# A change to a kernel

A Trainium2 kernel in raw Bass. Each change is traced through the code before it is run; then its result is given, and at the end why.

## The inputs

From the reference program:

~~~python
D_MODEL = 1024
BATCH = 1
SEQ = 512
DEPTH = 1
CTX_LEN = 256
GRID_W = 64
EPS = 1e-6
CHUNK = 128
A_GROUPS = 8
A_WIDTH = 1024
A_GROUP_DIM = A_WIDTH // A_GROUPS
N_HEADS = 16
N_KV_HEADS = 4
HEAD_DIM = 64
B_WIDTH = N_HEADS * HEAD_DIM
KV_WIDTH = N_KV_HEADS * HEAD_DIM
WINDOW = 128
BLOCK = 128
ROPE_BASE = 10000.0
N_EXPERTS = 16
CAPACITY_FACTOR = 2
D_EXPERT = 2048
OFF_U = 0
OFF_VA = OFF_U + A_WIDTH
OFF_Q = OFF_VA + A_WIDTH
OFF_K = OFF_Q + B_WIDTH
OFF_VB = OFF_K + KV_WIDTH
OFF_GATE = OFF_VB + KV_WIDTH
IN_COLS = OFF_GATE + 2 * D_MODEL
N_META = 16
N_DIR = 2
RWKV_HEADS = 8
RWKV_WIDTH = RWKV_HEADS * HEAD_DIM
DECAY_LORA = 64
ICL_LORA = 64
GATE_LORA = 160
LNX_EPS = 64e-5
ATTN_Q_HEADS = 8
ATTN_KV_HEADS = 2
ATTN_GROUP = ATTN_Q_HEADS // ATTN_KV_HEADS
ATTN_Q_WIDTH = ATTN_Q_HEADS * HEAD_DIM
ATTN_KV_WIDTH = ATTN_KV_HEADS * HEAD_DIM
Q_BLOCK = 128
ROPE_THETA = 10000.0
AXIS_DIM = HEAD_DIM // 2
AXIS_FREQS = AXIS_DIM // 2
D_FF = 4 * D_MODEL
NORM_EPS = 1e-6
def setup_inputs(seed=0):
    out = dict(first_inputs(seed))
    for name, value in second_inputs(seed + 1).items():
        if name != "x":
            out[name + "_2"] = value
    for name, value in third_inputs(seed + 2).items():
        if name != "x":
            out[name + "_3"] = value
    return out
def setup_inputs(seed=0):
    import zlib
    import numpy as np
    out = dict(_drawn_inputs(seed))
    spreads = {}
    factors = {'norm1_g': 2.829,
     'b_merge_gate': 8.0,
     'gmlp_ln_g': 4.497,
     'gmlp_ln_b': 8.0,
     'b_spatial': 8.0,
     'attn_sink': 64.0,
     'norm2_g': 3.139,
     'k_norm_g_2': 2.892,
     'pre_norm_3': 8.0,
     'post_norm_3': 8.0,
     'even_conv_b_3': 64.0,
     'ret_gn_3': 200.0,
     'q_a_norm_3': 8.0,
     'kv_a_norm_3': 8.0}
    for name, (base, spread) in spreads.items():
        noise = np.random.default_rng([zlib.crc32(name.encode()), seed]).standard_normal(out[name].shape)
        drawn = base * np.exp(spread * noise) if base else spread * noise
        out[name] = __import__('jax').numpy.asarray(drawn.astype(out[name].dtype))
    for name, factor in factors.items():
        out[name] = (out[name] * factor).astype(out[name].dtype)
    return out
~~~

## The kernel

This version passes the check below. Parts that the changes do not touch are left out, as marked.

~~~python
from contextlib import ExitStack, contextmanager
import numpy as np
import concourse.bass as bass
from concourse import mybir
ALU = mybir.AluOpType
ACT = mybir.ActivationFunctionType
AX = mybir.AxisListType
F32 = mybir.dt.float32
I32 = mybir.dt.int32
P = 128
D = 1024
KC = D // P
SEQ = 512
# ... lines 14 to 16 left out
SLOTS = 4
# ... lines 18 to 54 left out
    before = np.where(a[None] >= a[:, None], 0, neg)
    after = np.where(a[None] <= a[:, None], 0, neg)
# ... lines 57 to 60 left out
    before = [p < f, p > f]
# ... lines 62 to 84 left out
    at, where = 0, {}
# ... lines 86 to 97 left out
        self.sem, self.base, self.sent = sem, 0, 0
    def add(self, by):
        self.sent += by
        return by
    def at(self, n):
        return self.base + n
    def close(self):
        self.base += self.sent
        self.sent = 0
class Chain:
    def __init__(self, engine, count):
        self.engine, self.count = engine, count
    def __call__(self, ins):
        ins.then_inc(self.count.sem, self.count.add(1))
        self.engine.wait_ge(self.count.sem, self.count.at(self.count.sent))
# ... lines 113 to 119 left out
        self.slab = [self.slabs[:, i * self.slab_cols:(i + 1) * self.slab_cols] for i in range(7)]
# ... lines 121 to 126 left out
        self.small = sb("small", [P, 64])
        self.work = sb("work", [P, 2300])
        self.psum = ctx.enter_context(nc.psum_tensor("banks", [P, BANKS * 512], F32))
# ... lines 130 to 140 left out
        self.dve_step, self.act_step, self.pool_step = count("dve_step"), count("act_step"), count("pool_step")
# ... lines 142 to 165 left out
        self.tiles, self.named, self.issued, self.done = [], {}, 0, 0
# ... lines 167 to 170 left out
    def c(self, area, name, rows=slice(0, P)):
# ... lines 172 to 174 left out
    def col(self, name, i, rows=slice(0, P)):
        at = self.pcols[name] + i
        return self.param[rows, at:at + 1]
    def use_params(self, which, at=0):
        first = at
# ... lines 180 to 209 left out
        self.slot, self.turn, self.before, last, turns = [], [], [], {}, [0] * slots
# ... lines 211 to 245 left out
class DenseStage:
    def __init__(self, core, jobs, banks=range(BANKS), before=(), lanes=(), loads=(), pool_too=False):
        self.pool_too, self.later = pool_too, 0
        self.core, self.banks, self.before, self.lanes, self.loads = core, list(banks), before, lanes, loads
        self.ready = {}
        self.emptied = {"act": core.read_act, "dve": core.read_dve}
        self.work, self.units, self.first = [], [], {}
        count, full, nb = {"act": 0, "dve": 0}, 0, len(self.banks)
# ... lines 254 to 272 left out
    def after(self, name, i, other, j, by=1):
        self.ready[self.first[name] + i] = [lambda pe, k: self.wait_evicted(pe, other, j + by * k)]
    def wait_evicted(self, engine, name, i):
        unit = self.units[self.first[name] + i]
        sem = self.emptied[unit["by"]]
        engine.wait_ge(sem.sem, sem.at(unit["nth"]))
    def tensor(self, pe):
        core = self.core
        at = 0
        for group, gs in self.work:
            kcs = sum(kc for _, _, kc, _ in group)
            for n, kk0, kc, cw in group:
                core.weight_ready(pe, n)
                w = core.ring_tile(n)
                for i, u in enumerate(gs):
                    out = u["bank"][0:u["m"], 0:u["nn"]]
                    if kk0 == 0 and u["old"]:
                        freed = self.emptied[u["old"]["by"]]
                        pe.wait_ge(freed.sem, freed.at(u["old"]["nth"]))
# ... lines 292 to 304 left out
    def evictions(self, which, engine):
        core = self.core
        for group, gs in self.work:
            for t in range(len(group)):
                for u in gs:
                    if t == len(group) - 1:
# ... lines 311 to 315 left out
                            u["evict"](which, u["bank"][0:u["m"], 0:u["nn"]]).then_inc(self.emptied[which].sem, self.emptied[which].add(1))
                        if u["post"] and u["post"][0] == which:
# ... lines 318 to 323 stand in the diff
                pass
        later = self.later if name == "dve" else 0
        lanes = [(skip + later, (step for side in sides for step in side.steps(name, engine))) for skip, sides in self.lanes]
        for i, _ in enumerate(main):
            for skip, lane in lanes:
                if i >= skip:
                    next(lane, None)
        for _, lane in lanes:
            for _ in lane:
                pass
    def run(self):
        core = self.core
        with core.stage() as block:
            @block.tensor
            def _(pe):
                self.woven("pe", pe, self.tensor(pe))
            @block.sync
            def _(sp):
                for dst, src in self.loads:
                    sp.dma_start(dst, src).then_inc(core.loaded.sem, core.loaded.add(16))
                core.done = self.last_tile + 1
                core.issue_weights(sp, core.done)
                if self.transfers:
                    self.transfers(sp)
                if self.loads:
                    sp.wait_ge(core.loaded.sem, core.loaded.at(16 * len(self.loads)))
            @block.scalar
            def _(act):
                self.woven("act", act, self.evictions("act", act))
            @block.vector
            def _(dve):
                self.woven("dve", dve, self.evictions("dve", dve))
# ... lines 356 to 362 stand in the diff
    def pe(self, pe):
        return iter(())
    act = dve = pool = pe
    def ready(self, pe, k):
# ... lines 367 to 371 left out
            def _(sp):
                ahead(sp)
        @block.tensor
        def _(pe):
            for side in sides:
                for _ in side.steps("pe", pe):
                    pass
        @block.scalar
        def _(act):
            for side in sides:
                for _ in side.steps("act", act):
                    pass
        @block.vector
        def _(dve):
            for side in sides:
                for _ in side.steps("dve", dve):
                    pass
def units_of(x, tokens, read, by="act", post=None, first=0):
    def groups_for(c0, cw):
        for c in range(0, cw, P):
            m = min(P, cw - c)
            for t0, t1 in splits_of(tokens):
                ch = first + (c0 + c) // P
                yield (m, t1 - t0, lambda w, k, kk, c=c, m=m, t0=t0, t1=t1: (w[:, k, c:c + m], x(kk)[:, t0:t1]), by,
                       lambda eng, ps, ch=ch, t0=t0, t1=t1: read(eng, ps, ch, t0, t1),
                       post and (post[0], lambda eng, ch=ch, t0=t0, t1=t1: post[1](eng, ch, t0, t1)))
    return groups_for
# ... lines 399 to 402 left out
class Norm(Side):
    def __init__(self, core, sems, x, kc, tokens, squares, out, gain, n, eps=1e-6, shift=None, square=None, post=None, banks=(0, 2, 6),
                 keep=None, root_at=32):
        self.parted = False
        self.core, self.s, self.x, self.kc, self.tokens, self.squares, self.out = core, core.side[sems], x, kc, tokens, squares, out
        self.gain, self.n, self.eps, self.shift, self.square, self.post = gain, n, eps, shift, square, post
        self.wide = min(4, kc) if kc != 3 else 2
        bank = lambda i: core.psum[:, 512 * i:]
        self.part, self.sums, self.spread = bank(banks[0])[:, 0:tokens], bank(banks[1]), bank(banks[2])[:, 0:tokens]
# ... lines 412 to 414 left out
        sem = self.s["shifted" if self.shift else "chunk"]
# ... lines 416 to 425 left out
    def pe_sums(self, pe):
        core, s, mm, tokens = self.core, self.s, self.core.nc.tensor.matmul, self.tokens
        g, rows = self.wide, slice(0, 32 * self.wide)
# ... lines 429 to 438 left out
        pe.wait_ge(s["kept"].sem, s["kept"].at(1))
        for i, (t0, m) in enumerate(token_tiles(tokens)):
# ... lines 441 to 444 left out
        core, s, mm, tokens = self.core, self.s, self.core.nc.tensor.matmul, self.tokens
        if not self.parted:
            pe.wait_ge(s["inverse"].sem, s["inverse"].at(1))
        for i, (t0, m) in enumerate(token_tiles(tokens)):
# ... lines 449 to 453 left out
        core, s, nc, tokens = self.core, self.s, self.core.nc, self.tokens
# ... lines 455 to 458 left out
        rows = slice(0, 32 * self.wide)
        act.wait_ge(s["summed"].sem, s["summed"].at(1))
        nc.scalar.copy(self.keep[rows], self.part[rows]).then_inc(s["kept"].sem, s["kept"].add(1))
# ... lines 462 to 464 left out
        ins = root(core, self.root[:, 0:full], self.sums[:, 0:full], self.n, self.eps)
# ... lines 466 to 480 left out
        core, s, nc, tokens = self.core, self.s, self.core.nc, self.tokens
# ... lines 482 to 489 left out
        ins = nc.vector.reciprocal(self.root[:, 0:full], self.root[:, 0:full])
# ... lines 491 to 503 left out
                self.post(k).then_inc(s["step"].sem, s["step"].add(1))
# ... lines 505 to 543 left out
        self.pe, self.act, self.dve, self.ready = norm.pe_spread, norm.act_shift, norm.dve_scale, norm.ready
class TwoNorms(Side):
    def __init__(self, core, sems, x, squares, gain_squared, gain, out, keeps, root, meta=None):
        self.core, self.s, self.x, self.squares, self.gain_squared, self.gain, self.out = core, core.side[sems], x, squares, gain_squared, gain, out
        self.keeps, self.meta = keeps, meta
        self.part, self.sums, self.second = core.bank[0:2], core.bank[2], core.bank[3]
        self.first, self.both, self.spread_meta = core.bank[5], core.bank[7], core.bank[6][:, SEQ - META:SEQ]
# ... lines 551 to 554 left out
        core, s, mm = self.core, self.s, self.core.nc.tensor.matmul
# ... lines 556 to 567 left out
        for i, kept in enumerate(("kept", "shifted")):
# ... lines 569 to 581 left out
        core, s, nc = self.core, self.s, self.core.nc
        act.wait_ge(s["summed"].sem, s["summed"].at(1))
        nc.scalar.copy(self.keeps[0], self.part[0]).then_inc(s["kept"].sem, s["kept"].add(1))
# ... lines 585 to 593 left out
        step = Chain(dve, s["step"])
# ... lines 595 to 630 left out
        self.core, self.s, self.x, self.gain, self.out = core, core.side[sems], x, gain, out
# ... lines 632 to 636 left out
        core, s, mm, ident = self.core, self.s, self.core.nc.tensor.matmul, self.core.c("common", "ident")
# ... lines 638 to 650 left out
    def __init__(self, core, sems, x, chunks, tokens, squares, keep, sel, pick, per, n, eps, gain, out, banks, root, first=None,
                 after=None, scale=None, floor=None):
        self.after, self.scale, self.floor = after, scale, floor
        self.core, self.s, self.x, self.chunks, self.tokens, self.squares, self.keep = core, core.side[sems], x, chunks, tokens, squares, keep
# ... lines 655 to 657 left out
        self.part, self.sums, self.spread = bank(banks[0])[:, 0:tokens], bank(banks[1]), [bank(b)[:, 0:tokens] for b in banks[2:]]
        self.first = first
        tiles = token_tiles(tokens)
        self.col = lambda t, c: (t * chunks + c) * per
    def pe(self, pe):
        core, s, mm, tokens, per = self.core, self.s, self.core.nc.tensor.matmul, self.tokens, self.per
        for i, cs in enumerate(self.groups):
            if i:
                pe.wait_ge(s["kept"].sem, s["kept"].at(i))
# ... lines 667 to 673 left out
            pe.wait_ge(s["kept"].sem, s["kept"].at(i + 1))
# ... lines 675 to 696 left out
        core, s, nc, tokens = self.core, self.s, self.core.nc, self.tokens
# ... lines 698 to 706 left out
            nc.scalar.copy(self.keep[rows], self.part[rows]).then_inc(s["kept"].sem, s["kept"].add(1))
# ... lines 708 to 711 left out
        ins = root(core, self.root[:, 0:self.col(full, 0)], self.sums[:, 0:self.col(full, 0)], self.n, self.eps)
# ... lines 713 to 719 left out
        core, s, nc, tokens = self.core, self.s, self.core.nc, self.tokens
        for _ in self.groups:
# ... lines 722 to 842 left out
def token_groups(x, tokens, c, cw, read, by, c0=0):
    for t in range(0, tokens, P):
        m = min(P, tokens - t)
        yield (m, cw, lambda w, k, kk, t=t, m=m: (x[:, kk, t:t + m], w[:, k, c:c + cw]), by,
               lambda eng, ps, t=t // P: read(eng, ps, t, c0))
# ... lines 848 to 856 left out
def load(core, pairs):
    with core.stage() as block:
        @block.sync
        def _(sp):
            for dst, src in pairs:
                sp.dma_start(dst, src).then_inc(core.loaded.sem, core.loaded.add(16))
            core.issue_weights(sp, core.done)
            sp.wait_ge(core.loaded.sem, core.loaded.at(16 * len(pairs)))
class At:
    def __init__(self, tensor, at):
        self.tensor, self.at = tensor, at
# ... lines 868 to 874 stand in the diff
    stat = [core.small[:, 8 * i:8 * i + 8] for i in range(2)]
    one_pass = dv == 64
    s_ready, s_read, m_ready, e_ready, n_ready, t_ready, t_read, o_ready, o_read = (
        core.att[k] for k in ("s_ready", "s_read", "m_ready", "e_ready", "n_ready", "t_ready", "t_read", "o_ready", "o_read"))
    score = [core.psum[:, 1024 * h:1024 * (h + 1)] for h in range(2)]
    turned, result = core.psum[:, 4 * 512:7 * 512], core.bank[7]
# ... lines 881 to 886 stand in the diff
                m, heads = pairs[i][0], pairs[i][1]
                if i >= 1:
# ... lines 889 to 1229 left out
        def _(sp):
            for dst, src in pairs:
                sp.dma_start(dst, src).then_inc(core.loaded.sem, core.loaded.add(16))
            core.issue_weights(sp, 0)
            core.issue_weights(sp, 2)
            landed_at["context"] = at_context.at(at_context.add(16))
            sp.dma_start(ctx_x, dram["ctx"]).then_inc(at_context.sem, 16)
            landed_at["tables"] = at_tables.at(at_tables.add(16))
            sp.dma_start(core.area[:, 0:width], dram["first"]).then_inc(at_tables.sem, 16)
            core.done = 4
            core.issue_weights(sp, 4)
# ... lines 1241 to 1271 left out
        def _(act):
            def rows(i):
                act.wait_ge(core.weight_used.sem, i + 1)
                nc.scalar.copy(rows_a[:, i, :], core.bank[3 + i % 3][:, :]).then_inc(core.ada["rows"].sem, core.ada["rows"].add(1))
            loaded(act, 3)
            act.wait_ge(core.ada["cleared"].sem, core.ada["cleared"].at(1))
            nc.scalar.activation(silu_c[:, :, 0:2], cols("cc", 0, 16).rearrange("p (k j) -> p k j", j=2),
                                 ACT.Silu).then_inc(core.ada["silu"].sem, core.ada["silu"].add(1))
            of_x = norm_x.act_sums(act)
            next(of_x)
            next(of_x)
            for i in range(4):
                rows(i)
# ... lines 1285 to 1380 left out
        def _(dve):
            step = Chain(dve, core.dve_step)
            step(nc.vector.tensor_tensor(core.mod[:, 16:48, :], core.bank[5][:, 0:64].rearrange("p (j i) -> p j i", i=2),
                                         bada[:, 16:48].unsqueeze(2).broadcast_to([P, 32, 2]), ALU.add))
            nc.vector.scalar_tensor_tensor(out=core.gains[:, 16:24], in0=core.mod[:, 32:40, 0], scalar=1.0, in1=cols("g2", 0, 8),
                                           op0=ALU.add, op1=ALU.mult)
# ... lines 1387 to 1412 left out
    def gated(dve, p):
        return nc.vector.tensor_tensor(both(merged, p), raw[p % 2], both(ga, p), ALU.mult)
    def joined(dve, p):
        step(nc.vector.tensor_tensor(raw[p % 2], raw[p % 2], both(gb, p), ALU.mult))
        return nc.vector.tensor_tensor(both(merged, p), both(merged, p), raw[p % 2], ALU.add)
# ... lines 1418 to 1607 left out
        def _(sp):
            for dst, src in ahead_of:
                sp.dma_start(dst, src).then_inc(core.loaded.sem, core.loaded.add(16))
            core.done = n0 + EXPERTS * EXPERT_TILES
            core.issue_weights(sp, core.done)
            sp.wait_ge(core.loaded.sem, core.loaded.at(16 * len(ahead_of)))
# ... lines 1614 to 1770 left out
            def add(i):
                for ch in range(KC):
                    dve.wait_ge(moe["comb_full"].sem, moe["comb_full"].at(KC * i + ch + 1))
                    if i >= 1:
                        dve.wait_ge(moe["added"].sem, moe["added"].at(KC * (i - 1) + ch + 1))
                    nc.vector.scalar_tensor_tensor(out=x[:, ch, :], in0=CB[ch % 2][:, :], scalar=core.mod[:, 40 + ch, 0:1], in1=x[:, ch, :],
                                                   op0=ALU.mult, op1=ALU.add).then_inc(moe["added"].sem, moe["added"].add(1))
# ... lines 1778 to 1871 left out
def second_block(core):
# ... lines 1873 to 1986 left out
    outputs = HeadNorm(core, 3, y, 4, T, S5[:, 4:8], core.rstd[:, :], core.c("common", "halves32"), core.c("common", "pick8"), 2, 64, 64e-5,
                       lambda c: core.col("lnx_g", c), y, (3, 5, 6), small[:, 0:50],
                       first=lambda act, c: act.wait_ge(centred.s["chunk"].sem, centred.s["chunk"].at(c + 1)), after=gated_output)
# ... lines 1990 to 2002 left out
    turned.first = lambda pe, c: pe.wait_ge(normed.s["chunk"].sem, normed.s["chunk"].at(5))
    free, pair_of = Carve(spare[:, :, :].rearrange("p k c -> p (k c)")), lambda t, c: t[:, c:c + 2, :]
    scratch = Carve(core.work[:, T:])
    input_sums = [*(free(2 * T) for _ in range(3)), core.slab[2][:, 6 * T:8 * T]]
    in_halves = lambda k, a, b: H[:, 4 * k:4 * k + 4, a:b]
    q2 = SevenProducts(core, "q2", in_halves, T, input_sums, scratch, lambda p: pair_of(q, 2 * p), plain=False, sums_of="q2")
    sums_of_h = HalfSums(q2, core.dve_step, lambda dve: dve.wait_ge(again.s["chunk"].sem, again.s["chunk"].at(KC)))
    DenseStage(core, [("kv2", kv_groups)], banks=range(5), before=[again], lanes=[(0, [sums_of_h])]).run()
    def gate(name, to, i, **how):
# ... lines 2012 to 2015 left out
    for name, to, i in (("gb2", gb, 1), ("ga2", ga, 1), ("gb2", gb, 0), ("ga2", ga, 0)):
        scratch = Carve(core.work[:, T:])
        gates.append(gate(name, to, i, plain=False, sums_of=q2))
    for part in gates[2:]:
        part.place_free = lambda engine, p: engine.wait_ge(outputs.s["step"].sem, outputs.s["step"].at(2 * 4))
    SevenStage(core, [q2, *gates], banks=(0, 1, 2), lanes=[(0, [centred, outputs, normed, turned, Idle(2), other])]).run()
    pairs = []
    for j in range(4):
        kv = j // 2
        for t0 in range(0, T, P):
            mq = min(P, T - t0)
            heads = []
            for h in range(2):
                rows = slice(64 * h, 64 * h + 64)
                keys = k if h == kv else ks
                query = q[rows, j, t0:t0 + mq]
                segs = [([(query, keys[rows, 0, 0:SEQ])], 0, SEQ), ([(query, keys[rows, 0, SEQ:T])], SEQ, META)]
# ... lines 2033 to 2050 stand in the diff
        nc.scalar.activation(to, to, ACT.Relu).then_inc(core.act_step.sem, core.act_step.add(1))
        act.wait_ge(core.act_step.sem, core.act_step.at(core.act_step.sent))
        return nc.scalar.activation(to, to, ACT.Square)
# ... lines 2054 to 2058 left out
    normed = Norm(core, 0, X, KC, T, S3, H, lambda c: core.col("ffn_g", c), D)
    flat = Carve(spare[:, :, :].rearrange("p k c -> p (k c)"))
    normed_h = core.side[0]["chunk"]
    up = SevenProducts(core, "ff1", lambda k, a, b: H[:, 4 * k:4 * k + 4, a:b], T, core.slab[6], flat, lambda p: hidden[:, 2 * p:2 * p + 2, :],
                       relu_squared, ready=lambda dve: dve.wait_ge(normed_h.sem, normed_h.at(KC)))
    ring4 = spare[:, :, :].rearrange("p k c -> p (k c)")[:, 0:15 * T // 2].rearrange("p (k t) -> p k t", k=15)
    down = DeepProducts(core, "ff2", hidden, T, X, S6, H, ring4, core.rstd[:, 0:T // 2], Carve(core.work), up)
    SevenStage(core, [up, down], before=[normed], loads=loads, lanes=[(10, [Angles(core, 1, where, core.work[:, SEQ:2 * SEQ], len(loads))])]).run()
# ... lines 2067 to 2073 stand in the diff
        for part in parts:
            done = part.follow(done, uses, [core.bank[b] for b in banks])
# ... lines 2076 to 2081 stand in the diff
class SevenProducts:
# ... lines 2083 to 2089 stand in the diff
        self.next_sums, self.sums_made = None, False
        self.gate, self.late, self.hands_on, self.place_free = None, None, False, lambda engine, p: None
        self.ready = ready or (lambda dve: None)
        self.x_ready = x_ready or (lambda pe, k: None)
        self.halves = [(0, tokens // 2), (tokens // 2, tokens)]
        self.pairs = []
        for _, cw, group in core.named[name]:
# ... lines 2097 to 2099 left out
            for c in range(0, cw, 2 * wide):
                A = [[w[:, h * k:h * k + h, c + wide * i:c + wide * i + wide] for k in range(2)] for i in range(2)]
# ... lines 2102 to 2112 left out
    def sums_before(self, other):
        self.next_sums, other.sums_made = other, True
# ... lines 2115 to 2118 left out
    def gated(self, dve, p):
        if p < 0 and self.late:
            self.late.gated(dve, self.late.count + p)
        elif p >= 0:
            self.after(dve, "rows", p + 1)
            self.gate(dve, p)
# ... lines 2125 to 2139 left out
    def after(self, engine, name, n):
        s = self.core.seven[name]
        engine.wait_ge(s.sem, s.at(self.base[name] + n))
    def done(self, ins, name):
        s = self.core.seven[name]
        ins.then_inc(s.sem, s.add(1))
    def product_done(self, engine, p, which):
        n, _, final, _ = self.pairs[p]
        if which == 3 and final:
            engine.wait_ge(self.core.weight_used.sem, n + 1)
        else:
            before = sum(7 - pair[2] for pair in self.pairs[self.plain:p])
            self.after(engine, "product", before + self.ORDER.index(which) + 1)
    def pair_done(self, engine, p):
        if self.post:
            self.after(engine, "rows", p + 1)
        elif p < self.plain:
            self.after(engine, "plain_read", 4)
        else:
            self.after(engine, "out12", p - self.plain + 1)
# ... lines 2160 to 2225 left out
    def act(self, act):
        core, nc = self.core, self.core.nc
        if self.plain:
            for at, (i, j) in enumerate(((0, 0), (1, 0), (0, 1), (1, 1))):
                if self.pairs[0][2] and at == 3:
                    act.wait_ge(core.weight_used.sem, self.pairs[0][0] + 1)
# ... lines 2232 to 2263 left out
        if self.behind:
            for p in range(self.count - 2, self.count):
                self.after(act, "rows", p + 1)
                self.behind(act, p)
    def prepare(self, dve, p):
# ... lines 2269 to 2275 stand in the diff
        self.ready(dve)
        tt(T3, B[1][1], B[0][1], ALU.subtract)
        yield
# ... lines 2279 to 2283 left out
    def dve(self, dve):
        core, nc = self.core, self.core.nc
        tt = nc.vector.tensor_tensor
        if not self.sums_of and not self.sums_made:
# ... lines 2288 to 2294 stand in the diff
        for p in range(self.plain, self.count):
# ... lines 2296 to 2307 stand in the diff
                self.gated(dve, p - 2)
            self.place_free(dve, p)
# ... lines 2310 to 2314 left out
            self.after(dve, "u2", nth)
            self.done(tt(u3, bank(7), u2, ALU.add), "u3")
            self.after(dve, "u3", nth)
# ... lines 2318 to 2332 stand in the diff
            self.done(tt(self.to(p, 0, 1), bank(3), u2, ALU.add), "out12")
            next(next_sums, None)
# ... lines 2335 to 2342 left out
class DeepProducts:
    def __init__(self, core, name, x, tokens, out, T3, T2, T4, T4_last, scratch, up):
# ... lines 2345 to 2355 left out
        for q, (_, _, group) in enumerate(core.named[name]):
            for t, (tile, _, _, _) in enumerate(group):
                w = core.deep_tile(tile, 16)
                A = [[w[:, 8 * k:8 * k + 8, P * i:P * i + P] for k in range(2)] for i in range(2)]
# ... lines 2360 to 2366 left out
    def product_done(self, engine, i, which):
        if which == 3:
            engine.wait_ge(self.core.weight_used.sem, self.tiles[i][2] + 1)
        else:
            s = self.core.deep["product"]
            engine.wait_ge(s.sem, s.at(6 * i + self.order(i).index(which) + 1))
# ... lines 2373 to 2376 left out
    def pe(self, pe, before):
        core, s, mm = self.core, self.core.deep, self.core.nc.tensor.matmul
        after = lambda name, n: pe.wait_ge(s[name].sem, s[name].at(n))
# ... lines 2380 to 2491 left out
class Carve:
    def __init__(self, region):
        self.region, self.at = region, 0
    def __call__(self, n):
        self.at += n
        assert self.at <= self.region.shape[1]
        return self.region[:, self.at - n:self.at]
# ... lines 2499 to 2537 left out
    def col(self, name):
        return self.core.col(name, self.m)
TILE_STEPS = 13
LEVELS = (2, 4, 8, 16, 32)
TO_ACT, TO_DVE, ACT_READ, DVE_READ, MASKED = len(LEVELS) + 2, len(LEVELS) + 1, len(LEVELS) + 3, len(LEVELS) + 3, len(LEVELS) + 1
# ... lines 2543 to 2644 left out
    def pool(self, pool):
        w, p, nc, r, T = self.w, self.p, self.core.nc, self.core.rwkv, TOK2
        self.place_free("pool", pool)
        nc.gpsimd.memset(w.Vp[:, T:WIDE], 0.0)
        for d in range(2):
            ins = nc.gpsimd.memset(w.BK[:, d, :, T:WIDE], 0.0)
        ins.then_inc(r["padded"].sem, r["padded"].add(1))
        for _ in range(PRE_STEPS):
            yield
# ... lines 2654 to 2710 left out
def recurrence(core, pieces, streams, factors, ahead):
# ... lines 2712 to 2737 left out
    def tiles_done(engine, p):
        for st, n in zip(streams, plan.tiles[p]):
            if n == 0:
                continue
            engine.wait_ge(st.dve_read.sem, st.dve_read.at(DVE_READ * n))
# ... lines 2743 to 2745 left out
    def run(name, engine, tiles, scan):
        in_turn([*(tiles(st, plan.start[i], plan.jobs[i]) for i, st in enumerate(streams)),
                 in_rounds([(at, scan(p, w)) for p, (at, w) in enumerate(zip(scan_at, pieces))]),
                 in_rounds([(at, f.steps(name, engine)) for at, f in zip(pre_at, factors)])])
# ... lines 2750 to 2752 left out
    with core.stage() as block:
        @block.sync
        def _(sp):
            tiles_done(sp, 3)
            sp.wait_ge(r["states"].sem, r["states"].at(3 * LAST))
            ahead(sp)
        @block.tensor
        def _(pe):
# ... lines 2761 to 2780 left out
            def tiles(st, start, jobs):
                yield from idle_until(0, start)
                for i, parts in enumerate(jobs):
                    W, cs = P, range(2)
                    act_read = lambda n: pe.wait_ge(st.act_read.sem, st.act_read.at(ACT_READ * i + n))
                    dve_read = lambda n: pe.wait_ge(st.dve_read.sem, st.dve_read.at(DVE_READ * i + n))
# ... lines 2787 to 2815 left out
                    if last_piece(parts):
                        pe.wait_ge(r["ready"].sem, r["ready"].at(last_piece(parts)))
                    if i >= 1:
                        act_read(0)
                        dve_read(0)
                    products(2, "a", "b")
# ... lines 2822 to 2830 stand in the diff
                        act_read(2 + l)
                        if l < L - 1:
# ... lines 2833 to 2837 left out
                        if l < L - 1:
# ... lines 2839 to 2858 left out
                            if l in (2, 3):
                                if l == 2:
                                    pe.wait_ge(st.scaled.sem, st.scaled.at(2 * i + 1))
# ... lines 2862 to 2893 left out
        def _(act):
# ... lines 2895 to 2897 left out
            def tiles(st, start, jobs):
                yield from idle_until(0, start)
                for i, parts in enumerate(jobs):
# ... lines 2901 to 2903 left out
                    act.wait_ge(st.dve_read.sem, st.dve_read.at(DVE_READ * i + 1))
# ... lines 2905 to 3076 left out
class Angles(Side):
# ... lines 3078 to 3090 left out
    def dve(self, dve):
# ... lines 3092 to 3116 left out
        dve.wait_ge(self.s["step"].sem, self.s["step"].at(self.s["step"].sent))
# ... lines 3118 to 3120 left out
def third_block(core, out):
# ... lines 3122 to 3124 left out
    H, S2, S3, S4, S5, S6 = [s[:, :, 0:SEQ] for s in slabs[1:]]
    spare = core.ring[SLOTS - 1][:, :, :]
    c = lambda name: core.c("third", name)
    sin, cos = core.work[:, 1276:1788], core.work[:, 1788:2300]
    qk, R = S2, S2
    v = core.slab[3][:, 0:4 * D].rearrange("p (t c) -> p t c", t=4)
    norms = TwoNorms(core, 0, x, slabs[6][:, :, META:], core.gains[:, 0:8], core.gains[:, 8:16], H, [core.rstd[:, 0:SEQ], core.work[:, 0:SEQ]],
                     core.small[:, 32:48])
    two = lambda t, p: t[:, 2 * p:2 * p + 2, :]
    in_halves = lambda t: lambda k, a, b: t[:, 4 * k:4 * k + 4, a:b]
# ... lines 3135 to 3156 stand in the diff
    normed_h = norms.s["chunk"]
    scratch = Carve(flat[5])
    qk3 = SevenProducts(core, "qk3", in_halves(H), SEQ, flat[4], scratch, lambda p: two(qk, p), ready=lambda dve: dve.wait_ge(normed_h.sem, normed_h.at(KC)))
    cc = SevenProducts(core, "cc", in_halves(H), SEQ, flat[4], scratch, lambda p: two(u, p), plain=False, sums_of=qk3)
    rotated.first = lambda pe, c: qk3.pair_done(pe, c // 2)
    SevenStage(core, [qk3, cc], banks=range(5), before=[norms],
               lanes=[(1, [FirstNorm(norms, lambda k: core.col("final2", k))]), (16, [rotated])]).run()
# ... lines 3164 to 3174 stand in the diff
        nc.vector.tensor_tensor(two(conv, p), two(conv, p), two(u, p), ALU.mult).then_inc(gated.sem, gated.add(1))
    def gate_retention(dve, p):
        dve.wait_ge(normed.s["chunk"].sem, normed.s["chunk"].at(2 * p + 2))
        nc.vector.tensor_tensor(two(R, p), two(R, p), two(u, p), ALU.mult).then_inc(gated.sem, gated.add(1))
    def times_conv(dve, p):
        dve.wait_ge(gated.sem, gated.at(p + 1))
        return nc.vector.tensor_tensor(two(conv, p), two(conv, p), two(u, p), ALU.mult)
# ... lines 3182 to 3195 stand in the diff
        return Norm(core, 0, y, KC, SEQ, squares, y, lambda k: core.col("post", KC * i + k), D,
                    post=lambda k: nc.vector.tensor_tensor(x[:, k, :], x[:, k, :], y[:, k, :], ALU.add))
    SevenStage(core, [SevenProducts(core, "wo3", lambda k, a, b: (R, conv)[k][:, :, a:b], SEQ, core.slabs[:, 5 * core.slab_cols:], Carve(flat[1]),
# ... lines 3199 to 3201 left out
    pre.x_ready = lambda act, k: act.wait_ge(first.s["step"].sem, first.s["step"].at(k + 1))
    cq, ckv, kr, gate = S2[:, 0:3], S2[:, 3:5], S2[:, 5:6], spare
# ... lines 3204 to 3207 left out
    scratch = Carve(flat[5])
    latent = SevenProducts(core, "latent", in_halves(H), SEQ, flat[4], scratch, lambda p: two(S2, p),
                           ready=lambda dve: dve.wait_ge(normed_h.sem, normed_h.at(KC)))
# ... lines 3211 to 3218 left out
    def qb_groups(c0, cw):
        for h in range(2):
            yield (P, SEQ, lambda w, k, kk, at=P * h: (w[:, k, at:at + P], cq[:, kk, :]), "act",
                   lambda eng, ps, h=c0 // 192 + h: nc.scalar.copy(qn[:, h, :], ps))
# ... lines 3223 to 3232 left out
    turn.first = lambda pe, j: stage.wait_evicted(pe, "qb", 3 * j + 2)
# ... lines 3234 to 3251 left out
        def _(pe):
            for _ in last.pe(pe):
                pass
        @block.scalar
        def _(act):
            for _ in last.act(act):
                pass
        @block.vector
        def _(dve):
            for _ in last.dve(dve):
                pass
        @block.sync
        def _(sp):
            for k in range(KC):
                sp.wait_ge(last.s["step"].sem, last.s["step"].at(k + 1))
                sp.dma_start(out[:, k, :], x[:, k, :]).then_inc(core.stored.sem, core.stored.add(16))
            sp.wait_ge(core.stored.sem, core.stored.at(16 * KC))
# ... lines 3269 to 3420 left out
def kernel(**inputs):
# ... lines 3422 to 3425 left out
    dram = {k: nc.dram_tensor(f"in_{k}", a.shape, mybir.dt.from_np(a.dtype), kind="ExternalInput").ap() for k, a in arrays.items()}
# ... lines 3427 to 3430 left out
~~~

## The check

Each version is built for the chip and then run in the instruction-level simulator with its race detector on. The run must end, and the outputs must be finite and agree with the reference within bounds. A version can fail by a data race, a semaphore race, a deadlock, NaN or inf, wrong values, a read of memory that it has not written, or a refusal by the build. The simulator fills memory that was never written with NaN and refuses most reads of bytes that still belong to an earlier tile.

## Change 1, to the kernel above

~~~diff
--- before.py
+++ after.py
@@ -318,6 +318,8 @@
                             engine.wait_ge(self.emptied[u["by"]].sem, self.emptied[u["by"]].at(u["nth"]))
                             u["post"][1](engine)
                     yield
+    def of_pool(self, pool):
+        return self.units
     def woven(self, name, engine, main):
         for b in self.before:
             for _ in b.steps(name, engine):
@@ -356,7 +358,7 @@
             if self.pool_too:
                 @block.gpsimd
                 def _(pool):
-                    self.woven("pool", pool, self.units)
+                    self.woven("pool", pool, self.of_pool(pool))
 class Side:
     def steps(self, name, engine):
         return {"pe": self.pe, "act": self.act, "dve": self.dve, "pool": self.pool}[name](engine)
@@ -868,7 +870,7 @@
     def __getitem__(self, where):
         rows, cols = where
         return self.tensor[rows, cols.start - self.at:cols.stop - self.at]
-def attention(core, pairs, scale, rows, probs, dv, base=0, gate=None, rest=None):
+def attention(core, pairs, scale, rows, probs, dv, base=0, gate=None, rest=None, beside=None):
     nc, ident = core.nc, core.c("common", "ident")
     n, width = len(pairs), rows[0].shape[1] // 2
     row = [[r[:, h * width:(h + 1) * width] for h in range(2)] for r in rows]
@@ -881,6 +883,10 @@
     TAIL, R = 1024, 1280
     rest = probs if rest is None else [At(t, TAIL) for t in rest]
     with core.stage() as block:
+        if beside:
+            @block.gpsimd
+            def _(pool):
+                beside(pool)
         @block.tensor
         def _(pe):
             def scores(i):
@@ -2033,18 +2039,37 @@
                 blocks = [(v[0:min(P, T - b * P), b, kv * 64:kv * 64 + 64], min(P, T - b * P)) for b in range(5)]
                 heads.append((segs, 0, T, None, blocks, None))
             pairs.append((mq, heads, yb[:, j, t0:t0 + mq]))
+    in_spare = spare[:, :, :].rearrange("p k c -> p (k c)")
+    raw = [in_spare[:, 2 * T + 2 * T * i:4 * T + 2 * T * i].rearrange("p (k t) -> p k t", k=2) for i in range(2)]
+    to_raw = lambda p: raw[p % 2]
+    two_of = lambda t: lambda k, a, b: t[:, 2 * k:2 * k + 2, a:b]
+    pa = SevenProducts(core, "pa2", two_of(ya), T, core.slab[1][:, 0:4 * T], Carve(in_spare[:, 0:2 * T]), to_raw, lambda dve, p: None, "dve", plain=False,
+                       sums_of="the attention's stage", weights_by="pool")
+    def sums_of_ya(pool):
+        tt, step = nc.gpsimd.tensor_tensor, Chain(pool, core.pool_step)
+        B, (T1, T2, T3, T4) = pa.B, pa.T
+        tt(T3, B[1][1], B[0][1], ALU.subtract)
+        step(tt(T1, B[0][1], B[0][0], ALU.subtract))
+        step(tt(T2, B[1][1], T1, ALU.subtract))
+        step(tt(T4, B[1][0], T2, ALU.subtract))
     attention(core, pairs, 64 ** -0.5, [core.slab[3][:, 640 + 2 * T * i:640 + 2 * T * (i + 1)] for i in range(2)],
-              [core.slab[3][:, 640 + 4 * T:640 + 4 * T + 1408], core.slab[5][:, 4 * T:4 * T + 1408]], 64)
-    def joined(eng, ps, ch, t0, t1):
-        nc.vector.tensor_tensor(gb[:, ch, t0:t1], ps, gb[:, ch, t0:t1], ALU.mult).then_inc(core.dve_step.sem, core.dve_step.add(1))
-        nc.vector.wait_ge(core.dve_step.sem, core.dve_step.at(core.dve_step.sent))
-        return nc.vector.tensor_tensor(ga[:, ch, t0:t1], ga[:, ch, t0:t1], gb[:, ch, t0:t1], ALU.add)
-    gated = lambda eng, ps, ch, t0, t1: nc.vector.tensor_tensor(ga[:, ch, t0:t1], ps, ga[:, ch, t0:t1], ALU.mult)
-    DenseStage(core, [("pa2", units_of(lambda kk: ya[:, kk, :], T, gated, "dve")), ("pb2", units_of(lambda kk: yb[:, kk, :], T, joined, "dve"))]).run()
-    raw = [pair_of(S2, 2 * i) for i in range(2)]
+              [core.slab[3][:, 640 + 4 * T:640 + 4 * T + 1408], core.slab[5][:, 4 * T:4 * T + 1408]], 64, beside=lambda pool: sums_of_ya(pool))
+    step = Chain(nc.vector, core.dve_step)
+    def gated(dve, p):
+        return nc.vector.tensor_tensor(pair_of(ga, 2 * p), raw[p % 2], pair_of(ga, 2 * p), ALU.mult)
+    def joined(dve, p):
+        step(nc.vector.tensor_tensor(raw[p % 2], raw[p % 2], pair_of(gb, 2 * p), ALU.mult))
+        return nc.vector.tensor_tensor(pair_of(ga, 2 * p), pair_of(ga, 2 * p), raw[p % 2], ALU.add)
+    pb = SevenProducts(core, "pb2", two_of(yb), T, core.slab[1][:, 4 * T:8 * T], Carve(core.slab[2][:, 4 * T:]), to_raw, joined, "dve", plain=False,
+                       weights_by="pool")
+    pa.sums_before(pb)
     added = lambda dve, p: nc.vector.tensor_tensor(pair_of(X, 2 * p), raw[p % 2], pair_of(X, 2 * p), ALU.add)
-    SevenStage(core, [SevenProducts(core, "wo2", lambda k, a, b: ga[:, 4 * k:4 * k + 4, a:b], T, core.slab[5], Carve(core.slab[6]), lambda p: raw[p % 2],
-                                    added, "dve", behind=lambda act, p: nc.scalar.activation(pair_of(S3, 2 * p), pair_of(X, 2 * p), ACT.Square))]).run()
+    wo = SevenProducts(core, "wo2", lambda k, a, b: ga[:, 4 * k:4 * k + 4, a:b], T, core.slab[5], Carve(in_spare[:, 0:2 * T]), to_raw,
+                       added, "dve", ready=lambda dve: pb.pair_done(dve, 3), x_ready=lambda pe, k: pb.pair_done(pe, k // 2),
+                       behind=lambda act, p: nc.scalar.activation(pair_of(S3, 2 * p), pair_of(X, 2 * p), ACT.Square))
+    pa.post = gated
+    pb.place_free = lambda engine, p: pa.pair_done(engine, 2 + p) if p < 2 else None
+    SevenStage(core, [pa, pb, wo], pool_too=True).run()
     hidden = core.slabs[:, 2 * core.slab_cols:6 * core.slab_cols].rearrange("p (k t) -> p k t", k=4 * KC)
     def relu_squared(act, p):
         to = hidden[:, 2 * p:2 * p + 2, :]
@@ -2067,7 +2092,6 @@
 class SevenStage(DenseStage):
     def __init__(self, core, parts, before=(), lanes=(), loads=(), banks=range(BANKS), pool_too=False):
         self.core, self.parts, self.before, self.lanes, self.loads, self.pool_too = core, parts, before, lanes, loads, pool_too
-        self.units = range(sum(4 * part.count for part in parts)) if pool_too else ()
         self.last_tile = parts[-1].last_tile
         self.transfers, self.later = None, 1
         uses, done = [], {}
@@ -2076,6 +2100,9 @@
     def tensor(self, pe):
         for i, part in enumerate(self.parts):
             yield from part.pe(pe, self.before if i == 0 else ())
+    def of_pool(self, pool):
+        for part in self.parts:
+            yield from part.pool(pool)
     def evictions(self, which, engine):
         for part in self.parts:
             yield from part.act(engine) if which == "act" else part.dve(engine)
@@ -2083,7 +2110,8 @@
     ORDER = (4, 1, 6, 7, 2, 5, 3)
     READ = {4: "held", 1: "copied", 6: "u2", 7: "u3", 2: "out11", 5: "out22", 3: "out12"}
     def __init__(self, core, name, x, tokens, sums, scratch, out, post=None, by="act", ready=None, x_ready=None, plain=True, behind=None, sums_of=None,
-                 rows=False, scaled=None):
+                 rows=False, scaled=None, weights_by="dve"):
+        self.weights_by = weights_by
         self.core, self.name, self.out, self.post, self.by, self.plain = core, name, out, post, by, int(plain)
         self.behind, self.sums_of, self.rows, self.scaled = behind, sums_of, rows, scaled
         wide = 2 * P if rows else P
@@ -2269,7 +2297,25 @@
         n, first, _, A = self.pairs[p]
         if first or p == self.plain:
             self.core.weight_ready(dve, n)
-        self.done(self.core.nc.vector.tensor_tensor(A[1][0], A[0][0], A[1][0], ALU.subtract), "third")
+        self.done(dve.tensor_tensor(A[1][0], A[0][0], A[1][0], ALU.subtract), "third")
+    def weights_for(self, engine, p, which):
+        A, nth, tt = self.pairs[p][3], p - self.plain + 1, engine.tensor_tensor
+        self.product_done(engine, p, which)
+        if which == 4:
+            self.after(engine, "third", nth)
+            self.done(tt(A[1][1], A[1][1], A[1][0], ALU.subtract), "second")
+        if which == 1:
+            self.after(engine, "second", nth)
+            self.done(tt(A[0][0], A[1][1], A[0][0], ALU.add), "first")
+        if which == 2:
+            self.done(tt(A[0][1], A[0][1], A[1][1], ALU.subtract), "fourth")
+    def pool(self, pool):
+        for p in range(self.plain, self.count):
+            if self.weights_by == "pool":
+                self.prepare(pool, p)
+                for which in (4, 1, 2):
+                    self.weights_for(pool, p, which)
+            yield
     def make_sums(self, dve):
         tt, step = self.core.nc.vector.tensor_tensor, Chain(dve, self.core.seven["step"])
         B, (T1, T2, T3, T4) = self.B, self.T
@@ -2288,7 +2334,8 @@
             for _ in self.make_sums(dve):
                 pass
         next_sums = self.next_sums.make_sums(dve) if self.next_sums else iter(())
-        if self.count > self.plain:
+        by_dve = self.weights_by == "dve"
+        if self.count > self.plain and by_dve:
             self.prepare(dve, self.plain)
         for _ in range(4 * self.plain):
             yield
@@ -2296,12 +2343,9 @@
             A, nth = self.pairs[p][3], p - self.plain + 1
             s1, u2, u3 = self.s1[p % 2], self.u2, self.u3
             bank = lambda which: self.bank[p, which]
-            self.product_done(dve, p, 4)
-            self.after(dve, "third", nth)
-            self.done(tt(A[1][1], A[1][1], A[1][0], ALU.subtract), "second")
-            self.product_done(dve, p, 1)
-            self.after(dve, "second", nth)
-            self.done(tt(A[0][0], A[1][1], A[0][0], ALU.add), "first")
+            if by_dve:
+                self.weights_for(dve, p, 4)
+                self.weights_for(dve, p, 1)
             if self.post and self.by == "dve" and p:
                 self.finish(dve, p - 1)
             if self.gate or self.late and p < 2:
@@ -2318,15 +2362,17 @@
             self.after(dve, "held", nth)
             self.done(tt(self.to(p, 1, 0), self.to(p, 1, 0), u3, ALU.add), "out21")
             yield
-            self.product_done(dve, p, 2)
-            self.done(tt(A[0][1], A[0][1], A[1][1], ALU.subtract), "fourth")
+            if by_dve:
+                self.weights_for(dve, p, 2)
+            else:
+                self.product_done(dve, p, 2)
             self.done(tt(self.to(p, 0, 0), bank(2), s1, ALU.add), "out11")
             self.product_done(dve, p, 5)
             tt(u2, bank(5), u2, ALU.add)
             self.done(tt(self.to(p, 1, 1), bank(5), u3, ALU.add), "out22")
             next(next_sums, None)
             yield
-            if p + 1 < self.count:
+            if p + 1 < self.count and by_dve:
                 self.prepare(dve, p + 1)
             self.product_done(dve, p, 3)
             self.after(dve, "out22", nth)
@@ -2822,9 +2868,9 @@
                     with_both(0, lambda h, c, d: st.AB[half[c], h, 0:2 * P].rearrange("p (j d t) -> p j d t", j=2, d=2)[:, :, d, :])
                     products(3, "b", "a", away).then_inc(st.to_act.sem, st.to_act.add(1))
                     yield
-                    dve_read(2)
                     act_read(1)
                     with_both(1, lambda h, c, d: st.of_keys[half[c], h ^ c, :, 64 * d:64 * d + 64])
+                    dve_read(2)
                     crossing(448, 64, 64, st.M, st.D, home, away).then_inc(st.to_act.sem, st.to_act.add(1))
                     yield
                     for l in range(L):
@@ -3135,22 +3181,15 @@
     flat = [t[:, :] for t in core.slab]
     u, conv = S6, spare
     conv_done, tap = core.dve_step, (lambda j, k: core.col("conv_w", j * KC + k))
-    def convolve(dve, k, t0, t1):
-        step = Chain(dve, conv_done)
-        step(nc.vector.tensor_scalar(conv[:, k, :], u[:, k, :], tap(2, k), core.col("conv_b", k), ALU.mult, ALU.add))
-        for j, back in ((1, 1), (0, 2)):
-            step(nc.vector.scalar_tensor_tensor(out=conv[:, k, back:], in0=u[:, k, 0:SEQ - back], scalar=tap(j, k), in1=conv[:, k, back:],
-                                                op0=ALU.mult, op1=ALU.add))
     def into_conv(dve, p):
         step = Chain(dve, conv_done)
         step(nc.vector.tensor_tensor(two(u, p), two(conv, p), two(u, p), ALU.mult))
         for k in (2 * p, 2 * p + 1):
-            if k < KC - 1:
-                step(nc.vector.tensor_scalar(conv[:, k, :], u[:, k, :], tap(2, k), core.col("conv_b", k), ALU.mult, ALU.add))
-                step(nc.vector.scalar_tensor_tensor(out=conv[:, k, 1:], in0=u[:, k, 0:SEQ - 1], scalar=tap(1, k), in1=conv[:, k, 1:],
-                                                    op0=ALU.mult, op1=ALU.add))
-                ins = nc.vector.scalar_tensor_tensor(out=conv[:, k, 2:], in0=u[:, k, 0:SEQ - 2], scalar=tap(0, k), in1=conv[:, k, 2:],
-                                                     op0=ALU.mult, op1=ALU.add)
+            step(nc.vector.tensor_scalar(conv[:, k, :], u[:, k, :], tap(2, k), core.col("conv_b", k), ALU.mult, ALU.add))
+            step(nc.vector.scalar_tensor_tensor(out=conv[:, k, 1:], in0=u[:, k, 0:SEQ - 1], scalar=tap(1, k), in1=conv[:, k, 1:],
+                                                op0=ALU.mult, op1=ALU.add))
+            ins = nc.vector.scalar_tensor_tensor(out=conv[:, k, 2:], in0=u[:, k, 0:SEQ - 2], scalar=tap(0, k), in1=conv[:, k, 2:],
+                                                 op0=ALU.mult, op1=ALU.add)
         return ins
     rotated = Rope(core, 2, qk, KC, SEQ, core.c("common", "rot32"), cos, sin, (6, 7), core.work[:, 0:512])
     kept = Retention(core, lambda pe: v3.pair_done(pe, 1), qk[:, 0:4], qk[:, 4:8], v, R)
@@ -3164,11 +3203,10 @@
     scratch = Carve(flat[5][:, 2 * SEQ:])
     v3 = SevenProducts(core, "v3", in_halves(H), SEQ, flat[4], scratch, lambda p: v[:, :, 4 * P * p:4 * P * (p + 1)], plain=False, sums_of=qk3, rows=True)
     cx = SevenProducts(core, "cx", in_halves(H), SEQ, flat[4], Carve(flat[5][:, 2 * SEQ:]), lambda p: two(conv, p), into_conv, "dve", plain=False, sums_of=qk3)
-    SevenStage(core, [v3, cx], banks=(0, 1, 2), lanes=[(6, [kept])]).run()
     normed = HeadNorm(core, 1, R, KC, SEQ, S3, flat[5][:, 0:SEQ], core.c("common", "ones")[:, 0:32], core.c("common", "pick4"), 1, P, 1e-6,
-                      lambda k: core.col("gn", k), R, (3, 4, 5, 6), core.small[:, 0:32])
+                      lambda k: core.col("gn", k), R, (3, 4, 5, 6), core.small[:, 0:32], first=kept.all_taken)
     gated = core.side[5]["step"]
-    scratch = Carve(flat[5][:, SEQ:])
+    scratch = Carve(flat[5][:, 4 * SEQ:])
     def silu(act, p):
         return nc.scalar.activation(two(u, p), two(u, p), ACT.Silu)
     def gate_conv(dve, p):
@@ -3182,14 +3220,14 @@
     own = lambda p: two(u, p)
     gconv = SevenProducts(core, "gconv", in_halves(H), SEQ, flat[4], scratch, own, silu, plain=False, sums_of=qk3)
     gret = SevenProducts(core, "gret", in_halves(H), SEQ, flat[4], scratch, own, silu, plain=False, sums_of=qk3)
-    cb = SevenProducts(core, "cb", in_halves(H), SEQ, flat[4], Carve(flat[5][:, SEQ:]), own, times_conv, "dve", plain=False, sums_of=qk3)
-    gconv.place_free = lambda engine, p: convolve(engine, KC - 1, 0, SEQ) if engine is nc.vector and p == 0 else None
+    cb = SevenProducts(core, "cb", in_halves(H), SEQ, flat[4], Carve(flat[5][:, 2 * SEQ:]), own, times_conv, "dve", plain=False, sums_of=qk3)
+    gconv.place_free = lambda engine, p: cx.pair_done(engine, p)
     gconv.gate_with(gate_conv)
     gret.gate_with(gate_retention, gconv)
     cb.gate_with(None, gret)
     for i, part in enumerate((gret, cb)):
         part.place_free = lambda engine, p, i=i: engine.wait_ge(gated.sem, gated.at(4 * i + p + 1))
-    SevenStage(core, [gconv, gret, cb], banks=(0, 1, 2, 7), lanes=[(2, [normed])]).run()
+    SevenStage(core, [v3, cx, gconv, gret, cb], banks=(0, 1, 2), lanes=[(6, [kept, normed])]).run()
     def square_of(y, squares):
         return lambda act, p: nc.scalar.activation(two(squares, p), two(y, p), ACT.Square)
     def added(y, squares, i):
~~~

### Trace

1. The hunks, in order.
 - `DenseStage.of_pool` returns `self.units`, and `run` weaves `self.of_pool(pool)`.
 - `attention` gains `beside`, a Pool body in its stage.
 - `second_block`: dense `pa2`/`pb2` become SevenProducts `pa` and `pb`, in one stage with `wo`. Pool makes the sums of `ya` in `slab[1][:, 0:4T]`. `raw` moves to `in_spare[2T:6T]`, `pa` and `wo` scratch to `in_spare[0:2T]`, `pb` sums to `slab[1][4T:8T]`, and `pb` scratch to `slab[2][4T:]`.
 - `SevenStage.units` goes, and a new `of_pool` chains the `part.pool` generators.
 - SevenProducts gains `weights_by`, `weights_for` and `pool`; semaphores third, second, first and fourth.
 - `recurrence`: `dve_read(2)` moves below `with_both(1, ...)`.
 - `third_block`: `convolve` goes, two stages merge, scratches move in `flat[5]`, `normed` gets `first=kept.all_taken`, and bank 7 leaves the gates' set.

2. Pool work beside attention. T3 = B11-B01 is issued, then T1 with a wait, T2 (reads T1) with a wait, and T4 (reads T2) with a wait. T3 reads nothing made here. The Trainium skill's GPSIMD page says consecutive Pool instructions do not order different cores, but each core serves its own 16 partitions. These operands keep one partition range, and the dependent values have waits anyway. All operands are SBUF, as Pool requires. `ya` comes from the previous stage. Does `slab[1]` hold a live attention operand? The printed attention areas are in slabs 3 and 5; the placing of `q`, `k`, `ks` and `v` is left out.

3. Scratch sizes with T = 528. `s1` twice, `u2` and `u3` at one 128-row chunk by T/2 = 264 make 4*264 = 1056 = 2T, which is what `in_spare[0:2T]` offers. Sums of four-chunk inputs are 4 * 2 * 264 = 2112 = 4T, which matches `slab[1]`. `raw` ends at 6T = 3168, below 15T/2 = 3960, a span the passing `ring4` already takes from `spare`.

4. Weights on Pool, pair 0. `prepare` waits for the DMA by `weight_ready(pool, n)` and increments third to 1. `weights_for(4)` waits for product 4 and third 1, then makes second. `weights_for(1)` waits for product 1 and second 1, then makes first. `weights_for(2)` waits for product 2, then makes fourth. The order matches the old DVE body. Pair 1 prepares its own A columns. A pair not first on its tile has been covered by an earlier `weight_ready` on this same Pool queue. The last pair, p=3, ends the same way.

5. Can two engines' increments of "third" meet one wait? `pa` and `pb` use Pool: 4 + 4 increments. `wo` with plain=1 uses DVE, starting at p=1. Before it, DVE runs `self.ready(dve)`, which is `pb.pair_done(dve, 3)`, rows 4 of `pb`. That follows product 3 of pair 3, last in `ORDER`, which uses the modified weights. The matmul waits for the weights are left out but unchanged. Pool's own waits on third and second precede the increments that those products need. The counts are ordered through PE.

6. DVE no longer waits for products 4 and 1 when Pool makes the weights. Does it read bank 6 or 7 early? It still waits u2, u3 and held; the product waits near the `u2` line are left out and unchanged. Later products in `ORDER` imply 4 and 1. Product 2's wait survives in the `else` branch before `bank(2)` is read.

7. Reuse of `raw`. `pb` pair 0 writes raw[0] after `pa.pair_done(engine, 2)`, rows 3 of `pa`; pair 1 waits for rows 4. Pairs 2 and 3 use the within-part mechanism that the old `wo` used with its two buffers. `wo` has no `place_free`. Does its plain pair overwrite raw[0] while `pb` pair 2 is joining? Its PE reads run `x_ready` with k//2 = 0..3, so the plain products cannot finish before all four `joined` results. ACT copies after those products. DVE passes `ready`, which waits rows 4 as well. Closed.

8. Post chain. `gated` writes ga = raw*ga for pair p; `joined` multiplies raw by gb with a Chain wait, then adds into ga. The `pa` post of pair p and the `pb` post of pair p are separated by the `place_free` waits on rows 3 and 4, which cover rows 1 and 2. Assigning `pa.post = gated` after construction replaces a non-empty post with by="dve" unchanged. The sums of `yb` run through `pa.sums_before(pb)`, two `next` calls a pair.

9. `SevenStage.of_pool` yields count-plain turns where it yielded 4*count. With no lanes in the new stage the pacing has no effect. `woven` drains any remaining lanes. Which older stages pass `pool_too` is left out.

10. `recurrence`. `dve_read(2)` still stands before `crossing(..., st.M, st.D, ...)`. `with_both(1, ...)` writes `st.of_keys`, behind `act_read(1)`. Does it write PSUM columns that DVE's second read has not released? Its body is left out, so this stays open.

11. Third block memory. S3 is slab 3, where `v` lies, and `normed` squares into S3 while `kept` may read `v`. `first=kept.all_taken` gates each square; its body is left out. `normed`'s banks 3 to 6 are written by matmuls that follow the squares. The products keep to 0, 1, 2, so dropping bank 7 avoids retention's banks. Scratch: `cx` from 1024, `gconv` 2048 to 3072, `gret` 3072 to 4096 of 4224 columns, `cb` from 1024 to 2048, with two whole parts between `cx` and `cb`. `normed` keeps 0 to 512.

12. `u` and `conv`. `gconv` writes u pair p; `into_conv` of `cx` reads u there. `place_free` waits for `cx.pair_done(engine, p)`, rows p+1. Chunk 7 is now convolved inside `into_conv`, in the same three chained steps, from u that was waited for. `gate_conv` on pair p follows `place_free` of that pair on DVE, so conv is visible. `cx`'s last post is on DVE ahead of `gconv` in program order, so the wait can be met.

13. Could DVE wait for itself? `gate_retention(0)` waits `normed` chunk 2 from the shared lane. Main yields before it: v3 8, cx 16, gconv 16, and 8 of gret make 48. The lane starts at 6+1 = 7, which leaves about 41 lane steps for `kept` and `normed` on DVE. The step count of `kept` is left out; the printed lines show no shortage.

14. Weighing. The riskiest new access is ACT and DVE reusing `raw` across `pa`, `pb` and `wo`, closed by `pb.place_free`, `x_ready` and `ready`. The lane count of step 13 and the moved wait of step 10 remain as possible failures, a deadlock or a race. No printed line carries either to a failure, so the forecast is that the version passes.

Verdict before the run: it passes the check (chance of passing: 69 in 100).

### Result

The version passed the check. It also gave the right result on a Trainium2 chip.

## Why change 1 passed

A near version failed with a data race:

~~~text
RaceCondition: Single-core race (core 0)
WRITE(ring3) without proper synchronization with prior op READ(ring3) which is DVE instruction #1839, but this WRITE is only synchronized with DVE instructions through #1838.
Prior Instruction I-18837 : DVE TensorTensor wait:S[of_this_stage3]>=43 out=[dt.float32@slabs_set+19008:[[29568, 128], [1, 1056]]] in=[dt.float32@ring3_set+1056:[[4096, 128], [1, 1056]], dt.float32@slabs_set+19008:[[29568, 128], [1, 1056]]] op=AluOpType.mult  update:S[of_this_stage16]++1
[cut]
~~~

From that version to this one:

~~~diff
--- before.py
+++ after.py
@@ -2069,4 +2069,5 @@
                        behind=lambda act, p: nc.scalar.activation(pair_of(S3, 2 * p), pair_of(X, 2 * p), ACT.Square))
     pa.post = gated
+    pb.place_free = lambda engine, p: pa.pair_done(engine, 2 + p) if p < 2 else None
     SevenStage(core, [pa, pb, wo], pool_too=True).run()
     hidden = core.slabs[:, 2 * core.slab_cols:6 * core.slab_cols].rearrange("p (k t) -> p k t", k=4 * KC)
~~~

The place most likely to break is the hand-over of `raw` from `pa` to `pb`. `to_raw` gives `raw[p % 2]` in both parts, so `pb`'s pair 0 reuses the buffer of `pa`'s pair 2, and pair 1 that of pair 3. `pa`'s results are consumed later by `gated` on the Vector engine, which reads `raw[p % 2]`.

`pb.place_free = lambda engine, p: pa.pair_done(engine, 2 + p) if p < 2 else None` keeps it right. `pa` has a post, so `pair_done` takes `self.after(engine, "rows", p + 1)`: rows 3 before `pb`'s pair 0, rows 4 before pair 1.

The near version lacks that line, leaving the default that waits for nothing. Its message names a DVE `mult` reading `ring3` at 1056, which is 2T with T = 528, so `raw[0]`. Its output `slabs` at 19008 is 4 * 4224 + 2112: slab 4, chunk 4, so `gated` for pair 2. The write is covered only through DVE #1838, one short of that read, #1839. The writing instruction is cut; likely it is `pb`'s pair 0.

The deciding rule comes from the message and the code: a compute instruction's write to a reused buffer needs a wait or an explicit drain that covers its last reader.

The trace in hindsight. The forecast was right. Step 7 decided it: it put `pb`'s pair 0 behind rows 3 of `pa` and pair 1 behind rows 4, exactly the waits the near version lacks. One phrase in step 12 is false: "in the same three chained steps". In `into_conv` only the first two operations of a chunk pass through `step`; the third is assigned to `ins`. Steps 2, 5, 6, 9, 10, 11 and 13, among others, leaned on left-out lines, and step 12's place for `cx`'s last post is likewise unprinted. The passing run settles for the check the moved `dve_read(2)` of step 10 and the lane count of step 13: neither raced nor deadlocked.

To carry over. When two product parts are merged into one stage and share alternating result buffers, check that the second part's first writes to each buffer wait for the first part's last post that reads it, not merely for its products.
